# A change to a kernel

A Trainium2 kernel in Tile. Each change is traced through the code before it is run; then its result is given, and at the end why.

## The inputs

From the reference program:

~~~python
D_MODEL = 2048
BATCH = 1
SEQ = 512
DEPTH = 1
HEAD_DIM = 64
MIX_WIDTH = D_MODEL
N_HEADS_A = (MIX_WIDTH // 2) // HEAD_DIM
N_HEADS_B = (MIX_WIDTH // 2) // HEAD_DIM
WIDTH_A = N_HEADS_A * HEAD_DIM
WIDTH_B = N_HEADS_B * HEAD_DIM
IN_WIDTH = 4 * WIDTH_A + 4 * WIDTH_B
DILATED_CONFIGS = ((128, 1), (512, 4), (2048, 16))
NUM_BUCKETS = 32
T5_MAX_DISTANCE = 1024
GRID_W = 64
NA_ROWS = 8
NA_COLS = 16
NA_COL_BLOCKS = GRID_W // NA_COLS
NA_KEY_COLS = 2 * NA_COLS
DEEPNORM_ALPHA = (2.0 * DEPTH) ** 0.25
DEEPNORM_BETA = (8.0 * DEPTH) ** -0.25
LN_EPS = 1e-5
NEG_INF = -1e30
kernel_name = "hybrid_dilated_neighbourhood_encoder"
_drawn_inputs = setup_inputs
def setup_inputs(seed: int = 0) -> dict:
    key = jax.random.key(seed)
    ks = jax.random.split(key, 7)
    x = jax.random.normal(ks[0], (BATCH, SEQ, D_MODEL), jnp.float32)
    col_scale = np.ones((IN_WIDTH,), np.float32)
    col_scale[2 * WIDTH_A:3 * WIDTH_A] = DEEPNORM_BETA
    col_scale[4 * WIDTH_A + 2 * WIDTH_B:4 * WIDTH_A + 3 * WIDTH_B] = DEEPNORM_BETA
    w_in = (jax.random.normal(ks[1], (DEPTH, D_MODEL, IN_WIDTH), jnp.float32)
            * D_MODEL ** -0.5 * jnp.asarray(col_scale))
    w_out = jax.random.normal(ks[2], (DEPTH, MIX_WIDTH, D_MODEL), jnp.float32) * (MIX_WIDTH ** -0.5 * DEEPNORM_BETA)
    t5_bias = jax.random.normal(ks[3], (NUM_BUCKETS, N_HEADS_A), jnp.float32) * 0.5
    na_rpb = jax.random.normal(ks[4], (DEPTH, N_HEADS_B, 2 * NA_ROWS - 1, 2 * NA_COLS - 1), jnp.float32) * 0.5
    ln_gain = 1.0 + 0.05 * jax.random.normal(ks[5], (DEPTH, D_MODEL), jnp.float32)
    ln_bias = 0.02 * jax.random.normal(ks[6], (DEPTH, D_MODEL), jnp.float32)
    return {"x": x, "w_in": w_in, "w_out": w_out, "t5_bias": t5_bias,
            "na_rpb": na_rpb, "ln_gain": ln_gain, "ln_bias": ln_bias}
def setup_inputs(seed=0):
    import zlib
    import numpy as np
    out = dict(_drawn_inputs(seed))
    spreads = {}
    factors = {'t5_bias': 7.82, 'na_rpb': 6.29, 'ln_bias': 2.785}
    for name, (base, spread) in spreads.items():
        noise = np.random.default_rng([zlib.crc32(name.encode()), seed]).standard_normal(out[name].shape)
        drawn = base * np.exp(spread * noise) if base else spread * noise
        out[name] = __import__('jax').numpy.asarray(drawn.astype(out[name].dtype))
    for name, factor in factors.items():
        out[name] = (out[name] * factor).astype(out[name].dtype)
    return out
~~~

## The kernel

This version passes the check below. Parts that the changes do not touch are left out, as marked.

~~~python
import numpy as np
import concourse.bass as bass
import concourse.tile as tile
from concourse import mybir
F32 = mybir.dt.float32
F32R = mybir.dt.float32r
BF16 = mybir.dt.bfloat16
AF = mybir.ActivationFunctionType
ALU = mybir.AluOpType
D = 2048
S = 512
H = 16
KT = D // 128
PAIRS = 8
RPB = 15 * 31
PADB = 16
RPBW = 16 * RPB + 2 * PADB
ALPHA = 2.0 ** 0.25
EPS = 1e-5
BIG = 1e30
ROW = 1024
WARM = 6
HALF = 256
PROLOGUE = 10
def _buckets(rel):
    half, exact = 16, 8
    n = np.abs(rel)
    large = exact + (np.log(np.maximum(n, 1) / exact) / np.log(1024 / exact) * (half - exact)).astype(np.int64)
    large = np.minimum(large, half - 1)
    return (rel > 0).astype(np.int64) * half + np.where(n < exact, n, large)
def _bucket_rows():
    delta = np.arange(-511, 512)
    n = np.abs(delta)
    mult = (n <= 64) * 1.0 + (n <= 256) * (n % 4 == 0) + (n % 16 == 0)
    rows = np.zeros((33, ROW), np.float32)
    rows[_buckets(delta), np.arange(1023)] = -1.0
    with np.errstate(divide="ignore"):
        rows[32, :1023] = np.where(mult > 0, -np.log(mult), BIG)
    return rows
def _col_masks():
    m = np.full((3, 16, 48), BIG, np.float32)
    for cq in range(16):
        for v, (q0, k0, w) in enumerate(((0, 0, 24), (16, 8, 32), (48, 40, 24))):
            lo = min(max(q0 + cq - 8, 0), 48)
            for j in range(w):
                if lo <= k0 + j < lo + 16:
                    m[v, cq, j] = 0.0
    return np.ascontiguousarray(np.repeat(m.transpose(1, 0, 2), 8, axis=0))
def _view(t, offset, dims):
    return bass.AP(tensor=t.tensor, offset=t.offset + offset, ap=dims)
BLOCKS = (("k", 0), ("q", 0), ("v", 0), ("k", 1), ("q", 1), ("v", 1))
ORDER = [(m % 2, m // 2) for m in range(2 * PAIRS)]
EARLY, MID = 4, 4
AWAKE = 9
BIAS = ((0, 24), (192, 32), (448, 24))
BW = 640
def hybrid_layer(tc, xT, xn, w_in, w_early, w_mid, w_gate, w_out, t5x, brow, rpb, cmask, eye, gain, lbias, out):
    nc = tc.nc
    from contextlib import ExitStack
    with ExitStack() as ctx:
        const = ctx.enter_context(tc.tile_pool(name="const", bufs=1))
        arena = ctx.enter_context(tc.tile_pool(name="arena", bufs=1))
        small = ctx.enter_context(tc.tile_pool(name="small", bufs=4))
        dram = ctx.enter_context(tc.tile_pool(name="dram", bufs=1, space=bass.MemoryType.DRAM))
        pacc = ctx.enter_context(tc.tile_pool(name="pacc", bufs=4, space=bass.MemoryType.PSUM))
        pss = ctx.enter_context(tc.tile_pool(name="pss", bufs=2, space=bass.MemoryType.PSUM))
        pst = ctx.enter_context(tc.tile_pool(name="pst", bufs=2, space=bass.MemoryType.PSUM))
        def f(ap):
            return ap.bitcast(F32)
        def split(raw, hi, lo):
            nc.scalar.activation(hi, raw, AF.Copy)
            nc.vector.tensor_tensor(lo, raw, f(hi), ALU.subtract)
        sizes = {"x": 1024, "s": 2048, "c": 1024, "n": 512, "r": 1024, "h": 1024, "t": 1024, "b": 1152, "u": 1024}
        def slot(tag, dtype=F32, name=None):
            return arena.tile([128, sizes[tag[0]]], dtype, name=name or tag, tag=tag)
        class Ring:
            def __init__(self, *tags):
                self.tags, self.n = tags, 0
            def next(self, name, dtype=F32):
                tag = self.tags[self.n % len(self.tags)]
                self.n += 1
                return slot(tag, dtype, name)
        def bank(pool, name):
            tag = {id(pacc): "acc", id(pss): "sc", id(pst): "pt"}[id(pool)]
            return pool.tile([128, 512], F32, name=name, tag=tag)
        halves = Ring(*(f"h{i}" for i in range(6)))
        ring_b = Ring("b0", "b1")
        def load_split(ring, src, width=1024):
            raw = ring.next("wraw")[:, :width]
            nc.sync.dma_start(raw, src)
            h, l = halves.next("wh", F32R)[:, :width], halves.next("wl", F32R)[:, :width]
            split(raw, h, l)
            return h, l
        calm = arena.tile([128, 512], BF16, name="calm", tag="n0")
        nc.gpsimd.memset(calm, 0.0)
        idle = bank(pss, "sc")
        for _ in range(WARM):
            nc.tensor.matmul(idle, calm[:, 0:128], calm, start=True, stop=True)
        ident = const.tile([128, 128], F32, name="ident")
        eps = small.tile([128, 1], F32, name="eps", bufs=1)
        nc.vector.memset(eps, EPS)
        rows_d = dram.tile([H, 16, ROW], F32, name="rows_d")
        bias_d = dram.tile([H, 128, 560], F32, name="biasa_d"), dram.tile([H, 128, BW], F32, name="biasb_d")
        k_d = [dram.tile([PAIRS, 64, 2, 2, S], F32, name=f"k{g}_d") for g in range(2)]
        q_d = [dram.tile([PAIRS, 2, 64, 2, S], F32, name=f"q{g}_d") for g in range(2)]
        sg_d = dram.tile([2 * PAIRS, 128, S], F32, name="sg_d")
        rc_d = dram.tile([2 * PAIRS, 8, 128], F32, name="rc_d")
        v_d = [dram.tile([PAIRS, 128, 4, 256], F32, name=f"v{g}_d") for g in range(2)]
        def prep_a():
            nc.gpsimd.dma_start(ident, eye)
            bt = ring_b.next("bias")
            t5 = bt[0:33, 1024:1040]
            nc.gpsimd.dma_start(bt[0:33, :ROW], brow)
            nc.gpsimd.dma_start(t5, t5x)
            row = ring_b.next("bias")
            def rows():
                for i in range(2):
                    ps = bank(pst, "pt")
                    nc.tensor.matmul(ps[0:16], t5, bt[0:33, 512 * i:512 * i + 512], start=True, stop=True)
                    nc.scalar.activation(row[0:16, 512 * i:512 * i + 512], ps[0:16], AF.Copy)
                for c in range(16):
                    nc.gpsimd.dma_start(rows_d[:, c], row[0:16, :ROW])
            return rows
        def prep_heads(h0):
            for h in range(h0, h0 + 4):
                bt = ring_b.next("bias")[:, :560]
                for r in range(8):
                    nc.gpsimd.dma_start(bt[16 * r:16 * r + 16],
                                        _view(rows_d, h * 16 * ROW + 463 - 64 * r, [[ROW - 1, 16], [1, 560]]))
                nc.gpsimd.dma_start(bias_d[0][h], bt)
        def prep_b(g):
            held = []
            def rows():
                b0 = slot("b0", F32, "rpbs")
                r = b0[:, :720].rearrange("p (d j) -> p d j", d=15)
                masks = b0[:, 720:864].rearrange("p (v j) -> p v j", v=3)
                held.extend((r, masks))
                nc.gpsimd.dma_start(masks, cmask)
                for c in range(16):
                    nc.gpsimd.dma_start(r[8 * c:8 * c + 8],
                                      _view(rpb, PADB + 8 * g * RPB - 1 + c * (RPBW - 1), [[RPB, 8], [31, 15], [1, 48]]))
            def table(v):
                r, masks = held
                w, o = BIAS[v][1], 16 if v == 0 else 8
                gt = slot("b1", F32, "gt")[:, :15 * w].rearrange("p (d j) -> p d j", d=15)
                nc.gpsimd.tensor_tensor(gt, masks[:, v:v + 1, 0:w].to_broadcast([128, 15, w]), r[:, :, o:o + w],
                                        ALU.subtract)
                held.append(gt.rearrange("p d j -> p (d j)"))
            def write(v):
                at, w = BIAS[v]
                for k in range(8):
                    nc.gpsimd.dma_start(_view(bias_d[1], (1024 * g + 16 * k) * BW + at, [[BW, 16], [128 * BW, 8], [1, 8 * w]]),
                                      held[2][:, w * (7 - k):w * (7 - k) + 8 * w])
                held.pop()
            def both(v):
                write(v - 1)
                table(v)
            return [rows, lambda: None, lambda: table(0), lambda: both(1), lambda: both(2), lambda: write(2)]
        X = [slot(f"x{k}", F32R, f"xk{k}").rearrange("p (s q) -> p s q", s=2) for k in range(KT)]
        A5, A6, A3 = [], [], []
        for tag, n, ops in (("s0", 4, A5), ("s1", 4, A5), ("c0", 2, A6), ("c1", 2, A6),
                            *((f"n{i}", 1, A6) for i in range(4)), *((f"n{i}", 1, A3) for i in range(4, 12))):
            t = slot(tag, F32R, "op").rearrange("p (n s q) -> p n s q", n=n, s=2)
            ops += [t[:, i] for i in range(n)]
        def operand(i, k):
            src, off = {1: (X, 0), 7: (X, HALF), 2: (X, 0), 4: (X, HALF), 5: (A5, 0), 6: (A6, 0), 3: (A3, 0)}[i]
            a = src[k + 8] if i in (2, 4) else src[k]
            return a[:, 0, off:off + HALF], a[:, 1, off:off + HALF]
        temps = Ring("t0", "t1", "t2", "t3")
        vst = Ring("t4", "t5", "u0")
        def store_v(g, ch, half, t, src):
            o = vst.next("vst", F32R).rearrange("p (h e) -> p h e", h=8)
            s = src.rearrange("p (h e) -> p h e", h=8)
            nc.scalar.activation(o[:, :, 0:64], s, AF.Copy)
            nc.vector.tensor_tensor(o[:, :, 64:128], s, f(o[:, :, 0:64]), ALU.subtract)
            for b in range(2):
                at = 4 * ch * 128 * 1024 + 64 * half * 1024 + 256 * (2 * t + b)
                nc.sync.dma_start(_view(v_d[g], at, [[1024, 64], [128 * 1024, 4], [1, 256]]),
                                  f(o.rearrange("p h e -> p (h e)")[64 * b:64 * b + 64]))
        def store_kq(kind, g, ch, half, b, src):
            o = vst.next("kst", F32R)
            hi, lo = o[:, 0:512], o[:, 512:1024]
            if kind == "k":
                split(src, hi, lo)
            else:
                nc.scalar.activation(hi, src, AF.Copy, scale=-0.125)
                nc.vector.scalar_tensor_tensor(lo, src, -0.125, f(hi), op0=ALU.mult, op1=ALU.subtract)
            o = o.rearrange("p (s n q) -> p s n q", s=2, n=2)
            for n in range(2):
                for i in range(2):
                    if kind == "k":
                        to = k_d[g][4 * ch + 2 * b + n][:, :, i]
                        nc.sync.dma_start(to[:, :, HALF * half:HALF * half + HALF], f(o[64 * i:64 * i + 64, :, n]))
                    else:
                        to = q_d[g][4 * ch + 2 * b + n][i].rearrange("c a (b h q) -> c a h b q", b=4, h=2)[:, :, half]
                        for a in range(2):
                            nc.sync.dma_start(to[:, a], f(o[64 * a:64 * a + 64, i, n].rearrange("p (b q) -> p b q", b=4)))
        def turned_out(kind, two, b):
            pt = bank(pst, "pt")
            for n in range(2):
                o = pt[:, HALF * n:HALF * n + HALF]
                c = slice(256 * b + 128 * n, 256 * b + 128 * n + 128)
                for t in range(2):
                    if kind == "k":
                        to = o.rearrange("p (r b c) -> p b r c", r=4, b=4)[:, 2 * t:2 * t + 2]
                    else:
                        to = o[:, 128 * t:128 * t + 128]
                    nc.tensor.transpose(to, two[t][:, c], ident)
            return pt
        def silu(o, acc):
            nc.scalar.activation(o, acc, AF.Tanh, scale=0.5)
            nc.vector.scalar_tensor_tensor(o, o, 1.0, acc, op0=ALU.add, op1=ALU.mult)
        def plain_block(src):
            ring = Ring("r8", "r9", "t4", "t5", "t6", "t7")
            sums = Ring("t0", "t1")
            accs = [bank(pacc, "acc") for _ in range(EARLY)]
            width = 128 * EARLY
            def mms(n, k, w, j, c=slice(0, S)):
                h, l = X[k][:, 0, c], X[k][:, 1, c]
                m = slice(128 * j, 128 * j + 128)
                acc = accs[j][:, c]
                nc.tensor.matmul(acc, w[0][:, m], h, start=n == 0 and c.start == 0, stop=False)
                nc.tensor.matmul(acc, w[0][:, m], l, start=False, stop=False)
                nc.tensor.matmul(acc, w[1][:, m], h, start=False, stop=n == 15)
            raws, last = [], []
            for i in range(8):
                xr = slot(f"r{i}", F32, "xraw")[:, :1024].rearrange("p (s q) -> p s q", s=2)
                raws.append(xr)
                for s in range(2):
                    k, n = i + 8 * s, 2 * i + s
                    if n == 0:
                        raw = ring.next("wraw")
                        w = halves.next("wh", F32R), halves.next("wl", F32R)
                        c0, c1, near, far = slice(0, HALF), slice(HALF, S), slice(0, 256), slice(256, width)
                        warm = small.tile([128, 1], F32, name="warm", bufs=1)
                        with tc.manual_schedule(engines={mybir.EngineType.Activation}):
                            for c in (c0, c1):
                                nc.scalar.dma_start(xr[:, 0, c], xT[0][:, c])
                            nc.scalar.activation(warm, eps, AF.Copy)
                        for c in (near, far):
                            nc.sync.dma_start(raw[:, c], src[0][:, c])
                        nc.scalar.activation(w[0][:, near], raw[:, near], AF.Copy)
                        nc.vector.tensor_copy(X[0][:, 0, c0], xr[:, 0, c0])
# ... lines 244 to 270 left out
        def combine(k, xr, sums):
            a11, a12 = (xr[:, s, :HALF] for s in range(2))
            c = sums.next("sums")[:, :768].rearrange("p (n q) -> p n q", n=3)
            c2 = late[k // 4][:, k % 4]
            nc.vector.tensor_tensor(c[:, 0:2], xr[:, 0].rearrange("p (n q) -> p n q", n=2), xr[:, :, HALF:], ALU.subtract)
            nc.vector.tensor_tensor(c[:, 2], a11, c[:, 1], ALU.subtract)
            nc.vector.tensor_tensor(c2, a12, c[:, 2], ALU.subtract)
            split(c[:, 1], A5[k][:, 0], A5[k][:, 1])
            split(c[:, 2], A6[k][:, 0], A6[k][:, 1])
            split(c[:, 0], X[k][:, 0, HALF:], X[k][:, 1, HALF:])
# ... lines 281 to 283 left out
        def strassen_block(src, kind, g, hooks):
            base = len(jobs)
            units, tiles = (2, 1) if kind == "s" else (4, 2)
            def load(q, tags):
                def run():
                    for u in range(units):
                        raw = slot(tags[u], F32, "braw")
                        nc.sync.dma_start(raw, src[units * q + u])
                        raws[q].append(raw)
                return run
            raws = {q: [] for q in range(4)}
            def product(i, pool, q, other=None, onto=None):
                accs = [] if onto is None else onto
                first, skip = onto is None, onto is not None
                def add(u):
                    if other is not None:
                        nc.vector.tensor_tensor(raws[q][u], raws[q][u], raws[other][u], ALU.add)
                def high(u):
                    h = halves.next("wh", F32R)
                    nc.scalar.activation(h, raws[q][u], AF.Copy)
                    return h
                def low(u, h):
                    l = halves.next("wl", F32R)
                    nc.vector.tensor_tensor(l, raws[q][u], f(h), ALU.subtract)
                    return h, l
                def run(u, h, l):
                    if u == 0 and first:
                        accs.extend(bank(pool, "acc") for _ in range(tiles))
# ... lines 312 to 335 left out
            def at(product_, u, fn):
                behind.setdefault(base + units * product_ + u, []).append(fn)
            def sub(o, x, y):
                nc.vector.tensor_tensor(o, x, y, ALU.subtract)
            made = {}
            def pair(name):
                if name not in made:
                    t = temps.next(name)
                    made[name] = [t[:, :512], t[:, 512:]]
                return made[name]
# ... lines 346 to 356 left out
            else:
                for q, ahead, i in ((0, 6, 0), (1, 4, 1), (3, 2, 2)):
                    behind.setdefault(base - ahead if base else -4, []).append(load(q, tags[i]))
                at(2, 2, load(2, tags[1]))
            def keep(t):
                nc.scalar.activation(pair("r1")[t], p1[t], AF.Copy)
            def combine_(t):
                r1, u3, w, c22 = (pair(n)[t] for n in ("r1", "u3", "w", "c22"))
                sub(w, r1, p6[t])
                nc.vector.tensor_tensor(u3, p7[t], w, ALU.add)
                sub(c22, p5[t], u3)
            def last(name, t):
                r1, w = pair("r1")[t], pair("w")[t]
                if name == "c11":
                    if kind in "kq":
                        nc.scalar.activation(pair("u3")[t], p1[t], AF.Copy)
                elif name == "c12":
                    sub(r1, p5[t], w)
                elif name == "c21":
                    nc.vector.tensor_tensor(w, p7[t], w, ALU.add)
# ... lines 377 to 381 left out
            def turn_out(name, b):
                outs[name, b] = turned_out(kind, pair(home[name]), b)
            def put(name, ch, half, t):
                o = p1[t] if name == "c11" else pair(home[name])[t]
                if kind == "v":
                    store_v(g, ch, half, t, o)
                    return
                sg = vst.next("sg")[:, :512]
                silu(sg, o)
                for n in range(2):
                    nc.sync.dma_start(sg_d[EARLY + 2 * ch + n][:, HALF * half:HALF * half + HALF], sg[:, HALF * n:HALF * n + HALF])
            for t in range(tiles):
                for n, name, ch, half in ((4, "c22", 1, 1), (5, "c11", 0, 0), (6, "c12", 1, 0), (7, "c21", 0, 1)):
                    at(n, t, lambda t=t, name=name: last(name, t))
                    if kind not in "kq":
                        at(n, t + 1, lambda t=t, name=name, ch=ch, half=half: put(name, ch, half, t))
                        continue
                    at(n, t + 3, lambda t=t, name=name: turn_out(name, t))
                    at(n, t + 4, lambda t=t, name=name, ch=ch, half=half: store_kq(kind, g, ch, half, t, outs.pop((name, t))))
            sets[0], sets[2] = sets[2], sets[0]
        def run_blocks():
            ready = []
            for n in range(-4, len(jobs) + 8):
                if 0 <= n + 3 < len(jobs):
                    jobs[n + 3][0]()
                split_ = 0 <= n + 2 < len(jobs)
                if split_:
                    h = jobs[n + 2][1]()
                for fn in behind.pop(n, ()):
                    fn()
                if split_:
                    ready.append(jobs[n + 2][2](h))
                if 0 <= n < len(jobs):
                    jobs[n][3](*ready.pop(0))
        plain_block(w_early)
        hooks = {0: [lambda: None, prep_a()] + [lambda h=h: prep_heads(h) for h in range(0, 16, 4)], 2: prep_b(0), 3: prep_b(1)}
        for i, (kind, g) in enumerate(BLOCKS):
            strassen_block(w_in[16 * i:16 * i + 16], kind, g, iter(hooks.get(i, ())))
            if i == 0:
                for k in range(8):
                    behind.setdefault(4 + k, []).append(lambda k=k: split(late[k // 4][:, k % 4], A3[k][:, 0], A3[k][:, 1]))
            if i == 3:
                strassen_block(w_mid, "s", None, iter(()))
        with tc.manual_schedule(engines={mybir.EngineType.PE, mybir.EngineType.DVE, mybir.EngineType.Activation}):
            run_blocks()
        back = slot("s0", F32, "xback").rearrange("p (k q) -> p k q", k=8)
        for k in range(8):
            nc.sync.dma_start(back[:, k], xT[2 * k][:, HALF:])
            split(back[:, k], X[k][:, 0, HALF:], X[k][:, 1, HALF:])
        sg_out, sg_ring, rc_ring, y_ring = Ring("n6"), Ring("n8", "n9"), Ring("n10", "n11"), Ring("n5", "n7")
        stream = [w_gate[i] for i in range(2 * (2 * PAIRS - EARLY - MID))] + [w_out[8 * dc + u] for dc in range(4) for u in range(4)]
        raw_ring, raws, ready = Ring("r8", "r9", "c0", "c1"), [], []
        step, tasks = [-PROLOGUE], {}
        held = []
        def later(k, fn, dve=False):
            tasks.setdefault(step[0] + k, []).append((fn, dve))
        def prepare():
            while stream and len(raws) < 4:
                raws.append(raw_ring.next("wraw"))
                nc.sync.dma_start(raws[-1], stream.pop(0))
            if not raws:
                return
            raw = raws.pop(0)
            h, l = halves.next("wh", F32R), halves.next("wl", F32R)
            ready.append((h, l))
            later(1, lambda: nc.scalar.activation(h, raw, AF.Copy))
            later(2, lambda: nc.vector.tensor_tensor(l, raw, f(h), ALU.subtract), True)
        def next_weight():
            prepare()
            return ready.pop(0)
        s_ring, p_ring = Ring("n0", "n1"), Ring("n2", "n3", "n4")
        orders = "p (h b q) -> p b h q", "p (b h q) -> p b h q"
        def gate_unit(j):
            acc = bank(pacc, "acc")
            for u in range(2):
                wh, wl = next_weight()
                for n, (w, s) in enumerate(((wh, 0), (wh, 1), (wl, 0))):
                    for k in range(8):
                        nc.tensor.matmul(acc, w[:, k * 128:k * 128 + 128], X[8 * u + k][:, s],
                                         start=u == 0 and n == 0 and k == 0, stop=u == 1 and n == 2 and k == 7)
                        yield
            sg = sg_out.next("sgo")
            def second():
                nc.vector.scalar_tensor_tensor(sg, sg, 1.0, acc, op0=ALU.add, op1=ALU.mult)
                nc.gpsimd.dma_start(sg_d[j], sg)
            later(0, lambda: nc.scalar.activation(sg, acc, AF.Tanh, scale=0.5))
            later(1, second, True)
        lows = []
        for i in range(2):
            ql = slot(f"t{4 * i + 3}", F32R, "ql").rearrange("p (a n) -> p a n", a=2)
            nc.gpsimd.memset(f(ql), 0.0)
            lows.append(ql)
        def load_kq(i):
            g, j = ORDER[i]
            t0 = 4 * (i % 2)
            kt = slot(f"t{t0}", F32R, "k").rearrange("p (a n) -> p a n", a=2)
            qt = slot(f"t{t0 + 1}", F32R, "q").rearrange("p (a n) -> p a n", a=2)
            ql = lows[i % 2]
            nc.sync.dma_start(f(kt.rearrange("p a n -> p (a n)")), k_d[g][j].rearrange("c s a q -> (c s) (a q)"))
            nc.sync.dma_start(f(qt.rearrange("p a n -> p (a n)")), _view(q_d[g], j * 256 * S, [[2 * S, 64], [0, 2], [1, 2 * S]]))
            nc.sync.dma_start(f(ql[0:128:2].rearrange("p a n -> p (a n)")), q_d[g][j][1].rearrange("c a q -> c (a q)"))
            loaded[i] = qt, ql, kt
        def load_v(i):
            g, j = ORDER[i]
            vv = slot(f"t{4 * (i % 2) + 2}", F32R, "vv").rearrange("p (b e) -> p b e", b=4)
            if g == 0:
                nc.sync.dma_start(f(vv.rearrange("p b e -> p (b e)")), v_d[g][j].rearrange("p b e -> p (b e)"))
            else:
                at = j * 128 * 1024
                for p0, c0, n, col, blk in ((0, 0, 4, 8, 0), (64, 0, 3, 0, 1), (64, 3, 1, 0, 0)):
                    nc.sync.dma_start(f(vv[p0:p0 + 64, c0:c0 + n].rearrange("p b e -> p (b e)")),
                                      _view(v_d[g], at + 1024 * col + 256 * blk,
                                            [[16 * 1024, 8], [1024, 8], [1, 256 * n]]))
            vs[i] = vv.rearrange("p b (h e) -> p b h e", h=2)
        def load_sg(i):
            sgs[i] = sg_ring.next("sg")
            nc.sync.dma_start(sgs[i], sg_d[i])
        def softmax(sc, bias, n, grp, i, col, to=0, p=None):
            s = s_ring.next("s")
            p = p_ring.next("p") if p is None else p
            mn = small.tile([128, 1], F32, name="mn", tag="mn")
            if col == 0:
                dens[i] = small.tile([128, 8], F32, name="den", tag="den")
            den = dens[i][:, col:col + 1]
            flat = (s[:, :n], sc[:, :n])
            if grp == 1:
                flat = (t.rearrange("p (r c) -> p r c", r=8) for t in flat)
            nc.vector.tensor_tensor_reduce(*flat, bias, 1.0, 3e38, ALU.add, ALU.min, mn)
            order, c = "p (r b c) -> p b r c", 8 if grp else 16
            def exponent():
                nc.scalar.activation(p[:, to:to + n].rearrange("p (b r c) -> p b r c", r=8, c=c),
                                     s[:, :n].rearrange(order, r=8, c=c), AF.Exp, bias=mn, scale=-1.0, accum_out=den)
            return p, exponent
        COLS = ((0, 24), (8, 32), (24, 32), (40, 24))
        loaded, vs, biases, probs, turned, dens, sgs, yt, rcs = {}, {}, {}, {}, {}, {}, {}, {}, {}
        def head(h):
            g, j = ORDER[h // 2]
            return g, h // 2, h % 2, 2 * j + h % 2
        two, outers = [slot(f"b{i}", F32, "biases") for i in range(2)], []
        for t in two:
            outers.append((t[:, 640:896], t[:, 896:1152]))
            nc.gpsimd.memset(t[:, 640:704], 0.0)
            nc.gpsimd.memset(t[:, 1088:1152], 0.0)
        def load_bias(h):
            g, _, _, hg = head(h)
            bias = two[h % 2]
            n = BW if g else 560
            nc.sync.dma_start(bias[:, :n], bias_d[g][hg])
            biases[h] = bias
        def scores(n):
            h, b = divmod(n, 4)
            g, i, a, _ = head(h)
            qt, ql, kt = loaded[i]
            cols = slice(128 * b, 128 * b + 128)
            sc = bank(pss, "sc")
            o, ko = sc, kt[:, a]
            if g:
                rows = "p (r w) -> p r w"
                c0, w = COLS[b]
                o = sc[:, :8 * w].rearrange(rows, r=8)
                ko = ko.rearrange(rows, r=8)[:, :, c0:c0 + w]
            nc.tensor.matmul(o, qt[:, a, cols], ko, start=True, stop=False)
            nc.tensor.matmul(o, ql[:, a, cols], ko, start=False, stop=True)
            if g == 0:
                p, exponent = softmax(sc, biases[h][:, 48 - 16 * b:560 - 16 * b], 512, 0, i, 4 * a + b)
                probs[n] = p, 4
                return exponent
            at = BIAS[(0, 1, 1, 2)[b]][0]
            outer = {0: (64, outers[h % 2][0]), 3: (0, outers[h % 2][1])}
            p, exponent = softmax(sc, biases[h][:, at:at + 8 * w].rearrange(rows, r=8), 8 * w, 1, i, 4 * a + b,
                                  *outer.get(b, ()))
            probs[n] = p, 2
            return exponent
        def turn(n):
            h, b = divmod(n, 4)
            p, nch = probs.pop(n)
            if b == 0:
                turned[h] = slot("s0", F32R, "th"), slot("s1", F32R, "tl")
            pt = bank(pst, "pt").rearrange("p (k q) -> p k q", k=4)
            for k in range(nch):
                nc.tensor.transpose(pt[:, k], p[:, k * 128:k * 128 + 128], ident)
            if head(h)[0] == 0:
                th, tl = (t.rearrange("p (k q) -> p k q", k=4)[:, :, 128 * b:128 * b + 128] for t in turned[h])
            else:
                th, tl = (t[:, 256 * b:256 * b + 256].rearrange("p (k q) -> p k q", k=2) for t in turned[h])
            nc.scalar.activation(th, pt[:, :nch], AF.Copy)
            nc.vector.tensor_tensor(tl, pt[:, :nch], f(th), ALU.subtract)
        near = ((0, 0, 256, 128), (2, 256, 512, 640), (1, 128, 384, 384), (3, 0, 512, 0))
        full = tuple((k, 0, 512, 512 * k) for k in range(4))
        def values(h):
            g, i, a, _ = head(h)
            vv = vs[i]
            pv = bank(pss, "pv")
            parts = near if g else full
            for m, src in enumerate(turned.pop(h)):
                for n, (kc, q0, q1, at) in enumerate(parts):
                    o, w = pv[:, q0:q1], src[:, at:at + q1 - q0]
                    if g and kc == 3:
                        o = pv.rearrange("p (b q) -> p b q", b=4)[:, 0::3]
                        w = src[:, 0:1024].rearrange("p (s q) -> p s q", s=8)[:, 0::7]
                    nc.tensor.matmul(o, vv[:, kc, a], w, start=m == 0 and n == 0, stop=m == 1 and n == 3)
            if a == 0:
                yt[i] = y_ring.next("y")
            me, other = slice(64 * a, 64 * a + 64), slice(64 - 64 * a, 128 - 64 * a)
            return pv[me], pv[other], yt[i][me], tmp[me]
        def share(i):
            turn8 = bank(pst, "pt")[0:8, 0:128]
            nc.tensor.transpose(turn8, dens[i], ident)
            rc = rc_ring.next("rc")
            def send():
                nc.scalar.activation(row, turn8, AF.Copy)
                nc.gpsimd.dma_start(rc_d[i], row)
                for a in range(2):
                    nc.gpsimd.dma_start(rc[64 * a:64 * a + 64], _view(rc_d, 1024 * i + 512 * a, [[0, 64], [1, 512]]))
                rcs[i] = rc
            later(0, send)
        def gate(i):
            yp = yt[i].rearrange(orders[1], b=4, h=2)
            nc.vector.tensor_tensor(yp, yp, sgs[i].rearrange(orders[0], b=4, h=2), ALU.mult)
        def gated(i):
            y = yt[i]
            t = slot(y_tags[i], F32R, "yk").rearrange("p (s q) -> p s q", s=2)
            yk.append(t)
            later(0, lambda: nc.vector.tensor_tensor(y, y, rcs[i], ALU.mult), True)
            later(1, lambda: nc.scalar.activation(t[:, 0], y, AF.Copy, scale=0.5))
            later(2, lambda: nc.vector.scalar_tensor_tensor(t[:, 1], y, 0.5, f(t[:, 0]), op0=ALU.mult, op1=ALU.subtract), True)
        y_tags = [f"r{i}" for i in range(8)] + [f"x{i}" for i in range(6)] + ["x14", "x15"]
        yk, z = [], []
        st = [small.tile([128, 4 + i // 3, 6], F32, name=f"st{i}", tag=f"st{i}", bufs=1) for i in range(4)]
        def out_load(ring, dc, u):
            return load_split(ring, w_out[dc * 8 + u])
        def out_mms(acc, t, u, wh, wl, first, last, part=slice(0, 512)):
            c = slice(t * 128, t * 128 + 128)
            for kk in range(2):
                k = 2 * u + kk
                wk = slice(kk * 512 + part.start, kk * 512 + part.stop)
                for n, (s, w) in enumerate(((0, wh), (1, wh), (0, wl))):
                    nc.tensor.matmul(acc[:, part], yk[k][:, s, c], w[:, wk], start=first and kk == 0 and n == 0,
                                     stop=last and kk == 1 and n == 2)
                    yield
        def keep(t, to, acc):
            if t % 2:
                nc.vector.tensor_copy(to, acc)
            else:
                nc.scalar.activation(to, acc, AF.Copy)
        def out_first(dc):
            if dc % 2 == 0:
                for t in range(4):
                    z[t].append(slot(f"x{6 + 2 * t + dc // 2}", F32, f"z{t}").rearrange("p (s q) -> p s q", s=2))
            accs = [bank(pacc, "acc") for _ in range(4)]
            for u in range(4):
                wh, wl = next_weight()
                for t in range(4):
                    yield from out_mms(accs[t], t, u, wh, wl, u == 0, u == 3)
                    if u == 3:
                        later(0, lambda t=t: keep(t, z[t][dc // 2][:, dc % 2], accs[t]), t % 2 == 1)
        def fillers():
            for j in range(EARLY + MID, 2 * PAIRS):
                yield from gate_unit(j)
            z.extend([] for _ in range(4))
            for dc in range(4):
                yield from out_first(dc)
        tmp, row = (lambda t: (t[:, :512], t[0:8, 512:640]))(slot("u0", F32, "tmp"))
        filler = fillers()
        def fill(n):
            for _ in range(n):
                next(filler, None)
        def close():
            for fn, dve in tasks.pop(step[0], ()):
                if dve and 5 <= step[0] < 128 and step[0] % 4 == 1:
                    held.append(fn)
                else:
                    fn()
            step[0] += 1
        load_kq(0)
        load_bias(0)
        load_v(0)
        engines = {mybir.EngineType.PE, mybir.EngineType.SP, mybir.EngineType.DVE, mybir.EngineType.Activation}
        with tc.manual_schedule(engines=engines):
            prepare()
            for _ in range(3):
                close()
            while step[0] < 0:
                fill(7)
                close()
            for n in range(136):
                b, i = n % 4, n // 8
                mixing = n % 4 == 2 and 6 <= n <= 130
                amount = ((8, 6, 1, 6) if n < 64 else (8, 7, 1, 7))[b]
                if b == 0 and n < 124:
                    load_bias(n // 4 + 1)
                if n % 8 == 0 and n < 120:
                    load_kq(i + 1)
                if n % 8 == 4 and n < 128:
                    if n < 120:
                        load_v(i + 1)
                    load_sg(i)
                exponent = scores(n) if n < 128 else None
                while held:
                    held.pop(0)()
                if mixing:
                    if exponent:
                        exponent()
                    mine, theirs, y, t = values(n // 4 - 1)
                    nc.scalar.activation(t, theirs, AF.Copy)
                    nc.vector.tensor_tensor(y, mine, t, ALU.add)
                    fill(amount)
                else:
                    fill(amount // 2)
                if 2 <= n < 130:
                    turn(n - 2)
                if not mixing:
                    if exponent:
                        exponent()
                    fill(amount - amount // 2)
                if n >= 8 and n % 8 == 0:
                    later(0, lambda i=i: nc.vector.reciprocal(dens[i - 1], dens[i - 1]), True)
                if n >= 8 and n % 8 == 1:
                    share(i - 1)
                if n >= 8 and n % 8 == 4:
                    later(0, lambda i=i: gate(i - 1), True)
                if n % 8 == 1 and 2 <= i < 2 * PAIRS:
                    gated(i - 2)
                if n % 8 == 7 and i >= 2 * PAIRS - 1:
                    gated(i - 1)
                close()
            while tasks:
                close()
            fill(400)
            while tasks:
                close()
        z = [[zt[i // 2][:, i % 2] for i in range(4)] for zt in z]
        gb, bb = [], []
        for tiles, src, first in ((gb, gain, 0), (bb, lbias, 6)):
            for i in range(4):
                t = slot(f"n{first + i}", F32, "gain")
                nc.sync.dma_start(t, _view(src, 512 * i, [[0, 128], [1, 512]]))
                tiles.append(t)
        xl = {}
        def load_x(i):
            for t in range(4):
                if t % 2 == 0:
                    two = slot(f"s{t // 2}", F32, "xl").rearrange("p (t q) -> p t q", t=2)
                xl[t, i] = two[:, t % 2]
                nc.sync.dma_start(xl[t, i], xn[128 * t:128 * t + 128, 1024 * i:1024 * i + 1024])
        def residual(dc, t):
            xs = xl[t, dc // 2][:, 512 * (dc % 2):512 * (dc % 2) + 512]
            nc.vector.scalar_tensor_tensor(z[t][dc], xs, ALPHA, z[t][dc], op0=ALU.mult, op1=ALU.add)
        def finish(dc, t, acc, part=slice(0, 512), n=None):
            nc.vector.tensor_tensor(z[t][dc][:, part], acc[:, part], z[t][dc][:, part], ALU.add)
            nc.vector.bn_stats(st[t][:, dc if n is None else n], z[t][dc][:, part])
        def norm(t):
            mv = small.tile([128, 2], F32, name="mv", tag="mv")
            rs = small.tile([128, 1], F32, name="rs", tag="rs")
            nm = small.tile([128, 1], F32, name="nm", tag="nm")
            def centre(i):
                zt = z[t][i]
                nc.vector.scalar_tensor_tensor(zt, zt, mv[:, 0:1], gb[i], op0=ALU.subtract, op1=ALU.mult)
            def rescale(i):
                zt = z[t][i]
                nc.vector.scalar_tensor_tensor(zt, zt, rs, bb[i], op0=ALU.mult, op1=ALU.add)
                nc.sync.dma_start(out[t * 128:t * 128 + 128, 512 * i:512 * i + 512], zt)
            nc.vector.bn_aggr(mv, st[t])
            nc.scalar.activation(rs, mv[:, 1:2], AF.Sqrt, bias=eps)
            centre(1)
            nc.vector.reciprocal(rs, rs)
            if t == 2:
                rescale(1)
# ... lines 750 to 752 left out
                return
            nc.vector.scalar_tensor_tensor(nm, mv[:, 0:1], -1.0, rs, op0=ALU.mult, op1=ALU.mult)
            rescale(1)
            zt = z[t][0]
# ... lines 757 to 763 left out
        def shift_rows():
            raw, parts = slot("u0", F32, "lnraw"), slot("h0", F32R, "lnparts")
            for i, src in enumerate((gain, lbias)):
                nc.sync.dma_start(raw[:, 12 * i:12 * i + 12].rearrange("p (c j) -> p c j", c=3),
                                  _view(src, 0, [[4, 128], [512, 3], [1, 4]]))
            split(raw[:, :24], parts[:, :24], parts[:, 24:48])
            groups = slot("h1", F32R, "lnrows"), slot("h2", F32R, "lnrows")
            groups = groups[0][:, :512], groups[0][:, 512:], groups[1][:, :512]
            for r, at in enumerate((0, 24, 0, 12, 36)):
                for c in range(3):
                    nc.sync.dma_start(f(groups[c][r:r + 1]), f(parts[:, at + 4 * c:at + 4 * c + 4]))
            return groups
        def last_norm(rows):
            t = 3
            mv = small.tile([128, 2], F32, name="mv", tag="mv")
            rs = small.tile([128, 1], F32, name="rs", tag="rs")
            nm = small.tile([128, 1], F32, name="nm", tag="nm")
            nc.vector.bn_aggr(mv, st[t])
            nc.scalar.activation(rs, mv[:, 1:2], AF.Sqrt, bias=eps)
            def centre(i):
                zt = z[t][i]
                nc.vector.scalar_tensor_tensor(zt, zt, mv[:, 0:1], gb[i], op0=ALU.subtract, op1=ALU.mult)
            queues = [nc.sync, nc.scalar]
            def rescale(i, part, by):
                zt = z[t][i][:, part]
                nc.vector.scalar_tensor_tensor(zt, zt, rs, by, op0=ALU.mult, op1=ALU.add)
                queue = queues.pop(0)
                queues.append(queue)
                queue.dma_start(out[384:512, 512 * i + part.start:512 * i + part.stop], zt)
# ... lines 793 to 813 left out
        for dc in range(2):
# ... lines 815 to 830 left out
        nms = small.tile([128, 8], F32R, name="nms", bufs=1)
        nc.gpsimd.memset(f(nms), 1.0)
        wts = {}
        for dc in (2, 3):
# ... lines 835 to 867 left out
    def wide(m, c):
        a = m[:, :, c:c + 512].reshape(8, 2, 128, 512)
        return a.transpose(0, 2, 1, 3).reshape(8, 128, 1024)
    def narrow(c):
        a = w[:, :, c:c + 128].reshape(2, 8, 128, 128)
        return a.transpose(0, 2, 1, 3).reshape(2, 128, 1024)
# ... lines 874 to 879 left out
        half = [w[8 * i:8 * i + 8, :, c + 512 * j:c + 512 * j + 512].reshape(4, 2, 128, 512) for i in range(2) for j in range(2)]
# ... lines 881 to 889 left out
def kernel(x, w_in, w_out, t5_bias, na_rpb, ln_gain, ln_bias):
# ... lines 891 to 896 left out
    arrays = {
# ... lines 898 to 906 left out
        "rpb": np.tile(np.pad(na_rpb.reshape(-1), PADB), (16, 1)),
# ... lines 908 to 914 left out
    aps = {n[3:]: nc.dram_tensor(n, a.shape, mybir.dt.from_np(a.dtype), kind="ExternalInput").ap()
           for n, a in arrays.items()}
    out = nc.dram_tensor("out_0", (S, D), F32, kind="ExternalOutput").ap()
# ... lines 918 to 923 left out
~~~

## The check

Each version is built for the chip and then run in the instruction-level simulator with its race detector on. The run must end, and the outputs must be finite and agree with the reference within bounds. A version can fail by a data race, a semaphore race, a deadlock, NaN or inf, wrong values, a read of memory that it has not written, or a refusal by the build. The simulator fills memory that was never written with NaN and refuses most reads of bytes that still belong to an earlier tile. Tile gives a tile its slot at its first write; tiles of one tag take their slots in the order in which the code first writes them, while other ready work may be reordered; a deadlock over slots is found when the kernel is built.

## Change 1, to the kernel above

~~~diff
--- before.py
+++ after.py
@@ -102,7 +102,7 @@
         rows_d = dram.tile([H, 16, ROW], F32, name="rows_d")
         bias_d = dram.tile([H, 128, 560], F32, name="biasa_d"), dram.tile([H, 128, BW], F32, name="biasb_d")
         k_d = [dram.tile([PAIRS, 64, 2, 2, S], F32, name=f"k{g}_d") for g in range(2)]
-        q_d = [dram.tile([PAIRS, 2, 64, 2, S], F32, name=f"q{g}_d") for g in range(2)]
+        q_d = [dram.tile([PAIRS, 2, 128, S], F32, name=f"q{g}_d") for g in range(2)]
         sg_d = dram.tile([2 * PAIRS, 128, S], F32, name="sg_d")
         rc_d = dram.tile([2 * PAIRS, 8, 128], F32, name="rc_d")
         v_d = [dram.tile([PAIRS, 128, 4, 256], F32, name=f"v{g}_d") for g in range(2)]
@@ -192,9 +192,8 @@
                         to = k_d[g][4 * ch + 2 * b + n][:, :, i]
                         nc.sync.dma_start(to[:, :, HALF * half:HALF * half + HALF], f(o[64 * i:64 * i + 64, :, n]))
                     else:
-                        to = q_d[g][4 * ch + 2 * b + n][i].rearrange("c a (b h q) -> c a h b q", b=4, h=2)[:, :, half]
-                        for a in range(2):
-                            nc.sync.dma_start(to[:, a], f(o[64 * a:64 * a + 64, i, n].rearrange("p (b q) -> p b q", b=4)))
+                        to = q_d[g][4 * ch + 2 * b + n][i].rearrange("c (b h q) -> c h b q", b=4, h=2)[:, half]
+                        nc.sync.dma_start(to, f(o[:, i, n].rearrange("p (b q) -> p b q", b=4)))
         def turned_out(kind, two, b):
             pt = bank(pst, "pt")
             for n in range(2):
@@ -430,7 +429,7 @@
             split(back[:, k], X[k][:, 0, HALF:], X[k][:, 1, HALF:])
         sg_out, sg_ring, rc_ring, y_ring = Ring("n6"), Ring("n8", "n9"), Ring("n10", "n11"), Ring("n5", "n7")
         stream = [w_gate[i] for i in range(2 * (2 * PAIRS - EARLY - MID))] + [w_out[8 * dc + u] for dc in range(4) for u in range(4)]
-        raw_ring, raws, ready = Ring("r8", "r9", "c0", "c1"), [], []
+        raw_ring, raws, ready, lows_due = Ring("r8", "r9", "c0", "c1"), [], [], []
         step, tasks = [-PROLOGUE], {}
         held = []
         def later(k, fn, dve=False):
@@ -445,7 +444,15 @@
             h, l = halves.next("wh", F32R), halves.next("wl", F32R)
             ready.append((h, l))
             later(1, lambda: nc.scalar.activation(h, raw, AF.Copy))
-            later(2, lambda: nc.vector.tensor_tensor(l, raw, f(h), ALU.subtract), True)
+            def low():
+                if low in held:
+                    held.remove(low)
+                if not done:
+                    nc.vector.tensor_tensor(l, raw, f(h), ALU.subtract)
+                    done.append(True)
+            done = []
+            lows_due.append(low)
+            later(2, low, True)
         def next_weight():
             prepare()
             return ready.pop(0)
@@ -456,6 +463,8 @@
             for u in range(2):
                 wh, wl = next_weight()
                 for n, (w, s) in enumerate(((wh, 0), (wh, 1), (wl, 0))):
+                    if n == 2:
+                        lows_due.pop(0)()
                     for k in range(8):
                         nc.tensor.matmul(acc, w[:, k * 128:k * 128 + 128], X[8 * u + k][:, s],
                                          start=u == 0 and n == 0 and k == 0, stop=u == 1 and n == 2 and k == 7)
@@ -478,8 +487,8 @@
             qt = slot(f"t{t0 + 1}", F32R, "q").rearrange("p (a n) -> p a n", a=2)
             ql = lows[i % 2]
             nc.sync.dma_start(f(kt.rearrange("p a n -> p (a n)")), k_d[g][j].rearrange("c s a q -> (c s) (a q)"))
-            nc.sync.dma_start(f(qt.rearrange("p a n -> p (a n)")), _view(q_d[g], j * 256 * S, [[2 * S, 64], [0, 2], [1, 2 * S]]))
-            nc.sync.dma_start(f(ql[0:128:2].rearrange("p a n -> p (a n)")), q_d[g][j][1].rearrange("c a q -> c (a q)"))
+            nc.sync.dma_start(f(qt), _view(q_d[g], j * 256 * S, [[S, 64], [0, 2], [64 * S, 2], [1, S]]))
+            nc.sync.dma_start(f(ql[0:128:2]), q_d[g][j][1].rearrange("(a c) q -> c a q", a=2))
             loaded[i] = qt, ql, kt
         def load_v(i):
             g, j = ORDER[i]
@@ -602,11 +611,18 @@
             y = yt[i]
             t = slot(y_tags[i], F32R, "yk").rearrange("p (s q) -> p s q", s=2)
             yk.append(t)
-            later(0, lambda: nc.vector.tensor_tensor(y, y, rcs[i], ALU.mult), True)
-            later(1, lambda: nc.scalar.activation(t[:, 0], y, AF.Copy, scale=0.5))
-            later(2, lambda: nc.vector.scalar_tensor_tensor(t[:, 1], y, 0.5, f(t[:, 0]), op0=ALU.mult, op1=ALU.subtract), True)
+            def divide():
+                nc.vector.tensor_tensor(y, y, rcs[i], ALU.mult)
+                later(0, high)
+            def high():
+                nc.scalar.activation(t[:, 0], y, AF.Copy, scale=0.5)
+                held.insert(0, low)
+            def low():
+                nc.vector.scalar_tensor_tensor(t[:, 1], y, 0.5, f(t[:, 0]), op0=ALU.mult, op1=ALU.subtract)
+                split_y.add(i)
+            held.insert(0, divide)
         y_tags = [f"r{i}" for i in range(8)] + [f"x{i}" for i in range(6)] + ["x14", "x15"]
-        yk, z = [], []
+        yk, z, split_y = [], [], set()
         st = [small.tile([128, 4 + i // 3, 6], F32, name=f"st{i}", tag=f"st{i}", bufs=1) for i in range(4)]
         def out_load(ring, dc, u):
             return load_split(ring, w_out[dc * 8 + u])
@@ -614,6 +630,7 @@
             c = slice(t * 128, t * 128 + 128)
             for kk in range(2):
                 k = 2 * u + kk
+                assert k in split_y
                 wk = slice(kk * 512 + part.start, kk * 512 + part.stop)
                 for n, (s, w) in enumerate(((0, wh), (1, wh), (0, wl))):
                     nc.tensor.matmul(acc[:, part], yk[k][:, s, c], w[:, wk], start=first and kk == 0 and n == 0,
@@ -631,6 +648,7 @@
             accs = [bank(pacc, "acc") for _ in range(4)]
             for u in range(4):
                 wh, wl = next_weight()
+                lows_due.pop(0)()
                 for t in range(4):
                     yield from out_mms(accs[t], t, u, wh, wl, u == 0, u == 3)
                     if u == 3:
@@ -646,9 +664,12 @@
         def fill(n):
             for _ in range(n):
                 next(filler, None)
+        def behind_min(n):
+            for _ in range(min(n, len(held))):
+                held.pop(0)()
         def close():
             for fn, dve in tasks.pop(step[0], ()):
-                if dve and 5 <= step[0] < 128 and step[0] % 4 == 1:
+                if dve and 0 <= step[0] < 134:
                     held.append(fn)
                 else:
                     fn()
@@ -667,7 +688,7 @@
             for n in range(136):
                 b, i = n % 4, n // 8
                 mixing = n % 4 == 2 and 6 <= n <= 130
-                amount = ((8, 6, 1, 6) if n < 64 else (8, 7, 1, 7))[b]
+                amount = ((5, 6, 4, 6) if n < 64 else (6, 7, 4, 6))[b]
                 if b == 0 and n < 124:
                     load_bias(n // 4 + 1)
                 if n % 8 == 0 and n < 120:
@@ -677,25 +698,27 @@
                         load_v(i + 1)
                     load_sg(i)
                 exponent = scores(n) if n < 128 else None
-                while held:
-                    held.pop(0)()
                 if mixing:
                     if exponent:
                         exponent()
+                    behind_min(2)
+                    fill(2)
                     mine, theirs, y, t = values(n // 4 - 1)
                     nc.scalar.activation(t, theirs, AF.Copy)
                     nc.vector.tensor_tensor(y, mine, t, ALU.add)
-                    fill(amount)
+                    fill(amount - 2)
                 else:
-                    fill(amount // 2)
+                    fill(2)
                 if 2 <= n < 130:
                     turn(n - 2)
+                if b == 3 or n >= 134:
+                    behind_min(99 if n >= 134 else 1 if len(held) < 4 else 2)
                 if not mixing:
                     if exponent:
                         exponent()
-                    fill(amount - amount // 2)
+                    fill(amount - 2)
                 if n >= 8 and n % 8 == 0:
-                    later(0, lambda i=i: nc.vector.reciprocal(dens[i - 1], dens[i - 1]), True)
+                    later(0, lambda i=i: nc.vector.reciprocal(dens[i - 1], dens[i - 1]))
                 if n >= 8 and n % 8 == 1:
                     share(i - 1)
                 if n >= 8 and n % 8 == 4:
@@ -705,11 +728,11 @@
                 if n % 8 == 7 and i >= 2 * PAIRS - 1:
                     gated(i - 1)
                 close()
-            while tasks:
-                close()
-            fill(400)
-            while tasks:
-                close()
+            for n in (0, 400):
+                fill(n)
+                while tasks or held:
+                    behind_min(99)
+                    close()
         z = [[zt[i // 2][:, i % 2] for i in range(4)] for zt in z]
         gb, bb = [], []
         for tiles, src, first in ((gb, gain, 0), (bb, lbias, 6)):
~~~

### Trace

**Step 1. The hunks, in order.**
- `q_d` becomes `[PAIRS, 2, 128, S]`. A pair still spans 256*S elements.
- `store_kq`: one DMA of 128 partitions replaces two of 64.
- A new list `lows_due` is added.
- - `prepare`: the low split becomes a function `low`, run once.
- `gate_unit`: forces its low at `n == 2`, before the `wl` matmuls.
- `load_kq`: new views for `qt` and `ql`.
- - `gated`: divide and low go in through `held.insert(0, ...)`, the high between them through `later(0, high)`, and `split_y` is filled.
- `out_mms`: asserts `k in split_y`. `out_first`: forces its low.
- `close`: every DVE task of steps 0 to 133 goes to `held`, where before only steps with `% 4 == 1` did.
- Loop: new amounts. `held` is drained by 2 when mixing, by 1 or 2 at `b == 3` below n = 134, and by up to 99 from there. The reciprocal is not held.
- The tail drains tasks and `held`.

**Step 2. The q layout.** The store target is `q_d[g][pair][i]`, `[128, 512]`, viewed `c h b q` and cut at `half` to `[128, 4, 64]`. The source `o[:, i, n]` is `[128, 256]` as `[128, 4, 64]`. Row 64a+c holds head a, channel c. The `qt` view `[[S,64],[0,2],[64*S,2],[1,S]]` yields c, a duplicate, a, q. That matches partitions 2c and 2c+1 with `(a n)` inside. The `ql` view reads row 64a+c as `c a q` into the even partitions, and the odd ones keep the memset zeros. The values agree. The `qt` source has four dims against a `[128, 2, 512]` destination. The old pair also differed in shape, `[64, 2, 1024]` against `[128, 1024]`. The Trainium skill does not say whether a four-dim source is refused, so a small doubt stays open.

**Step 3. Is any forced low run before its high?** Weight w is taken at filler call 24w+1, which prepares weight w+1, and that high runs one step later. Consecutive takes lie at least three steps apart even at 7 calls a step. `lows_due` and `ready` are filled together and popped in the same order: 16 pops from gates, 16 from `out_first`, 32 weights in `stream`. The `done` list stops a second run. This closes.

**Step 4. Filler position by step.** The prologue has three closes (-10 to -8), then 7 x 7 = 49 calls. Steps 0 to 63 add 16 x 21 = 336, for 385. The gates use 8 x 48 = 384 calls, so `out_first(0)` emits its first matmul at n = 63. After that the amounts are 6, 7, 4, 6. Totals after each step:
- n=75: 454, n=76: 460, n=77: 467, n=78: 471
- n=79: 477, n=80: 483, n=81: 490, n=82: 494, n=83: 500

**Step 5. Can the new assert fire?** For pair i, `gated` inserts `divide` at step 8i+17. It runs at 8i+18 (mixing), the high at that close, and the low at 8i+19, the divide and the low each at the front of the list. Pair 7 is split at n = 75. Its first reader, `k == 7` in `u == 3`, is call 460 at n = 76. The assert holds by one step. The y slot (`n5`/`n7`) is written again at 8i+22, after the low at 8i+19, so it closes too.

**Step 6. Does `gate(i)` precede the high that reads y?** It is appended at close 8i+12, and drains follow at 8i+14 and 8i+15. A hand run of `held` from n = 0 leaves at most three entries in the printed early steps. For example, close 20 gives second, low, gate; n = 22 takes two and n = 23 takes the gate. That is before the divide at 25. For pair 14, the gate is appended at 124 and is reachable at 126 and 127, ahead of the divide run at 130. No fault here.

**Step 7. `held` from n = 64 on.**
- Close 64: second of the last gate. n = 65: divide in front, then low 17. n = 66 runs divide and second. n = 67 runs the y low. n = 68 forces low 17. Close 68: gate(7), run at 70.
- Close 70: low 18, run at 71. n = 74: divide. Close 74: low 19, y low in front. n = 75: y low. n = 76: low 19 forced. Close 76: gate(8), run at 78.
- Close 78: low 20 (prepared at 76). `keep(1)` is registered at call 384+85 = 469, inside n = 78. List: low 20, keep 1.
- n = 79: length 2, so one entry runs: low 20. Left: keep 1.

**Step 8. Question: when is `keep(3)` of dc = 0 emitted, and what waits for it?** It is registered at call 384+97 = 481, in n = 80. Close 80 holds it because `dve and 0 <= step[0] < 134`. List: keep 1, keep 3.
- n = 81: `gated(8)` puts divide in front.
- n = 82: `behind_min(2)` runs divide and keep 1. Close 82 appends low 21 and puts the y low in front. List: y low, keep 3, low 21.
- n = 83: length 3 is below 4, so only the y low runs.
- n = 84 and 85: no drain.
- n = 86: keep 3 is emitted.

**Step 9. The PSUM side.** `pacc` has `bufs=4`, and `accs = [bank(pacc, "acc") for _ in range(4)]` takes all four. For dc = 1 the fourth accumulator is first written at call 480+19 = 499, in n = 83. By then the other three banks belong to the new t = 0, 1, 2 accumulators. The only remaining bank is one still read by keep 3, whichever free bank each tile picked. That matmul therefore waits for keep 3.

**Step 10. Does DVE reach keep 3?** PE and DVE are both in `engines` of `manual_schedule`, so each follows the order of the code. At n = 84, `scores(84)` puts its matmuls on PE behind call 499, and `softmax` puts `tensor_tensor_reduce` on DVE, reading that bank, ahead of keep 3 at n = 86. The chain closes: matmul 499 waits for keep 3; keep 3 sits behind the reduce of step 84; the reduce waits for score matmuls behind matmul 499. TensorE matmuls run in program order and VectorE is strict FIFO, as the Trainium skill states in its tensor engine page, so nothing passes.

**Step 11. Is keep 1 a separate cycle?** The new t = 1 accumulator starts at call 487, n = 81, and keep 1 follows the reduce of n = 82. `keep(2)` is on ACT and not held, and its bank could serve t = 1. Then t = 2, call 493 in n = 82, comes after keep 1. So that one depends on the bank choice; keep 3 does not. The old `close` ran keep 3 at close 80 directly, since 80 % 4 is 0.

**Step 12. Remaining places.** The reciprocal at close 8i+8 follows the last `exponent` of the pair and precedes `share`. In the tail, `behind_min(99)` runs before `close`, so a chained high lands in a step that is still to be popped. Both close.

**Step 13. Weighing.** The q layout and the low splits hold. The four-dim load is a minor doubt. The held `keep(3)` forms a cycle over the four `acc` slots on every bank choice, and slot deadlocks are found at the build. The forecast is a deadlock.

Verdict before the run: it deadlocks (chance of passing: 10 in 100).

### Result

The version deadlocked.

~~~text
DeadlockException: Deadlock detected!
Tile wraw_8790 (needed by I-8791, InstDMACopy from kernel.py::90) is waiting for a slot of tag 'b0' of pool 'arena' (bufs=1); all of that tag's slots are held by biases_4966.
Tile wraw_8820 (needed by I-8821, InstDMACopy from kernel.py::90) is waiting for a slot of tag 'b1' of pool 'arena' (bufs=1); all of that tag's slots are held by biases_4967.
Tile lnraw_8928 (needed by I-8930, InstDMACopy from kernel.py::790) is waiting for a slot of tag 'u0' of pool 'arena' (bufs=1); all of that tag's slots are held by tmp_4976.
Tile acc_7264 (needed by I-7357, InstMatmult from kernel.py::636) is waiting for a slot of tag 'acc' (without tag= or offset=, a tile's tag is its name) of pool 'pacc' (bufs=4); all of that tag's slots are held by acc_6789, acc_7261, acc_7262, acc_7263.
Tile wraw_7385 (needed by I-7386, InstDMACopy from kernel.py::440) is waiting for a slot of tag 'r9' of pool 'arena' (bufs=1); all of that tag's slots are held by wraw_6924.
If the tiles on a line above must be live at the same time, raise bufs= for their tag or give some of them another tag.
  line 941, in kernel: with tile.TileContext(nc, schedule_with_timeline_sim=True) as tc:
~~~

## Trying a fix

Steps 8 to 10 found it. acc_7264, needed by I-7357 at line 636, is the fourth accumulator of dc = 1; acc_7261 to acc_7263 are its siblings, and acc_6789 is the bank that the held keep(3) still reads. The keeps must leave `held`.

~~~diff
--- before.py
+++ after.py
@@ -653,5 +653,5 @@
                     yield from out_mms(accs[t], t, u, wh, wl, u == 0, u == 3)
                     if u == 3:
-                        later(0, lambda t=t: keep(t, z[t][dc // 2][:, dc % 2], accs[t]), t % 2 == 1)
+                        later(0, lambda t=t: keep(t, z[t][dc // 2][:, dc % 2], accs[t]))
         def fillers():
             for j in range(EARLY + MID, 2 * PAIRS):
~~~

Each keep is now emitted at the close of the step that registers it. Its accumulator index is first written again 18 filler calls later, and no step has more than 7, so a close lies between them. `held` only gets shorter, so gates and low splits do not come later. The forced lows keep the raw slots moving. What remains is the four-dim q load, whose values and race checks the deadlock may have hidden. Chance of passing: 85 in 100.

The patched version was refused by the build.

~~~text
ValueError: Unable to balance aps with more than 3 dims for APs q_4978 and q0_d_92 with shapes [128, 2, 1, 512] and [64, 2, 2, 512]; aps [[1024, 128], [512, 2], [1, 1], [1, 512]] and [[512, 64], [0, 2], [32768, 2], [1, 512]]
  Generated at kernel.py:490
  line 941, in kernel: with tile.TileContext(nc, schedule_with_timeline_sim=True) as tc:
~~~

### A second try, on top of the first

The first try met its fault: no slot deadlock is reported now, and a refusal that it hid shows. It is the small doubt of step 2. The message names the `qt` load in `load_kq`, where the change reads head a, channel c from row 64a+c. For q0_d_92 the source is `[[S, 64], [0, 2], [64 * S, 2], [1, S]]`, with 64 * 512 = 32768. The row pair no longer joins into one run of 2 * S, so four real dims stay, and the build balances at most three. The old view had only `[1, 2 * S]` inside. A repair must drop one dim and keep the layout. One DMA per head leaves `[[S, 64], [0, 2], [1, S]]`. The changed `ql` load and `q_d` store have three dims each and can stay.

~~~diff
--- before.py
+++ after.py
@@ -488,5 +488,6 @@
             ql = lows[i % 2]
             nc.sync.dma_start(f(kt.rearrange("p a n -> p (a n)")), k_d[g][j].rearrange("c s a q -> (c s) (a q)"))
-            nc.sync.dma_start(f(qt), _view(q_d[g], j * 256 * S, [[S, 64], [0, 2], [64 * S, 2], [1, S]]))
+            for a in range(2):
+                nc.sync.dma_start(f(qt[:, a]), _view(q_d[g], (j * 256 + 64 * a) * S, [[S, 64], [0, 2], [1, S]]))
             nc.sync.dma_start(f(ql[0:128:2]), q_d[g][j][1].rearrange("(a c) q -> c a q", a=2))
             loaded[i] = qt, ql, kt
~~~

Each load pairs a [128, 512] destination with a [64, 2, 512] source, the kind of split the old load already needed, so three dims suffice. Head a starts at row 64a of part 0 and fills `qt[:, a]`, with the values of step 2. The two writes are disjoint, and the score matmuls wait for them. One more DMA per pair is the only new issue. A refusal of the `ql` view or a wrong value elsewhere remains possible. Chance of passing: 88 in 100.

The patched version passed the check.

The run confirms that splitting the `qt` load clears the refusal, and the check passes with both patches; the patched version was not run on a chip. Both cure their faults. Given up are the holding of the odd keeps and one q load per pair. "`held` only gets shorter, so gates and low splits do not come later" does not follow: at `b == 3`, fewer than four entries drain one, not two.

## Why change 1 failed

Two rules decide, the first the deadlock and the second the refusal behind it. By the message and the code, a slot is free only after its tile's last use, and each engine listed in `manual_schedule` keeps code order. So a release may not stand behind work that needs the blocked write. The old code protected `keep(3)`: its `close` held only steps with `step[0] % 4 == 1`, and its loop emptied `held` in the next step. The second rule is the build's: at most three dims are balanced. The old joined run of `2 * S` kept within it.

On a chip. The build stops while the instructions are being ordered, so no program exists and nothing reaches a chip.

On a chip. The build stops while the instructions are being ordered, so no program exists and nothing reaches a chip.

The trace in hindsight. The forecast of a deadlock was right. Steps 8 to 10 decided it; calls 481 and 499, steps 80, 83 and 86, and the contents of `held` all recount.

Step 5 is false in its general claim, "For pair i, `gated` inserts `divide` at step 8i+17": pairs 14 and 15 go in at n = 127 and n = 135, not 129 and 137. Pair 14 is still divided at 130, so nothing turns on it.

Step 11's doubt about `keep(1)` is settled: only one tile of the earlier group still holds a slot. Step 2's doubt is settled too, the other way from step 13's "The q layout and the low splits hold": the values agree, but the build refuses the four-dim `qt` load once the deadlock is gone. It was a second fault, weighed as minor. The patched version keeps the layout and loads each head by its own DMA.

To carry over. When a change defers tasks that release slots, under a fixed engine order, find the step that emits each release and compare it with the first write that needs the slot. Check whether that write stands, on its own engine, before something that the release's engine must first wait for. When a change also alters a DRAM layout, count the dims of each DMA's view that no longer merge; agreeing values do not make the view one that the build accepts.
